# A change to a kernel

A Trainium2 kernel in Tile. Each change is traced through the code before it is run; then its result is given, and at the end why.

## The inputs

From the reference program:

~~~python
D_MODEL = 1024
BATCH = 1
SEQ = 1024
DEPTH = 2
CHUNK = 64
N_A = max(1, DEPTH // 2)
N_B = DEPTH - N_A
GDN_HEADS = 8
GDN_HEAD_DIM = 128
GDN_WIDTH = GDN_HEADS * GDN_HEAD_DIM
CONV_WIDTH = 4
SB_HEADS = 16
SB_HEAD_DIM = 64
SB_WIDTH = SB_HEADS * SB_HEAD_DIM
Q_BLOCK = 128
EPS = 1e-6
kernel_name = "yoco_gdn_stickbreaking_trunk"
_drawn_inputs = setup_inputs
def setup_inputs(seed: int = 0) -> dict:
    key = jax.random.key(seed)
    ks = jax.random.split(key, 24)
    D = D_MODEL
    nrm = lambda k, shape, s: jax.random.normal(k, shape, jnp.float32) * s
    dt = jnp.exp(jax.random.uniform(ks[8], (N_A, GDN_HEADS), minval=np.log(1e-3), maxval=np.log(1e-1)))
    return {
        "x": nrm(ks[0], (BATCH, SEQ, D), 1.0),
        "c": nrm(ks[1], (BATCH, D), 1.0),
        "norm_g": 1.0 + nrm(ks[2], (DEPTH, D), 0.02),
        "w_ada": nrm(ks[3], (DEPTH, D, 3 * D), 0.5 * D ** -0.5),
        "b_ada": nrm(ks[4], (DEPTH, 3 * D), 0.02),
        "w_in_a": nrm(ks[5], (N_A, D, 4 * GDN_WIDTH + 2 * GDN_HEADS), D ** -0.5),
        "conv_w_a": nrm(ks[6], (N_A, CONV_WIDTH, 3 * GDN_WIDTH), CONV_WIDTH ** -0.5),
        "a_log_a": jnp.log(jax.random.uniform(ks[7], (N_A, GDN_HEADS), minval=1.0, maxval=16.0)),
        "dt_bias_a": dt + jnp.log(-jnp.expm1(-dt)),
        "o_gain_a": 1.0 + nrm(ks[9], (N_A, GDN_HEAD_DIM), 0.02),
        "w_out_a": nrm(ks[10], (N_A, GDN_WIDTH, D), GDN_WIDTH ** -0.5),
        "kv_norm_g": 1.0 + nrm(ks[11], (D,), 0.02),
        "w_ada_kv": nrm(ks[12], (D, 2 * D), 0.5 * D ** -0.5),
        "b_ada_kv": nrm(ks[13], (2 * D,), 0.02),
        "w_kv": nrm(ks[14], (D, 2 * SB_WIDTH), D ** -0.5),
        "k_gain": 1.0 + nrm(ks[15], (SB_HEAD_DIM,), 0.02),
        "w_in_b": nrm(ks[16], (N_B, D, 2 * SB_WIDTH), D ** -0.5),
        "q_gain_b": 1.0 + nrm(ks[17], (N_B, SB_HEAD_DIM), 0.02),
        "w_out_b": nrm(ks[18], (N_B, SB_WIDTH, D), SB_WIDTH ** -0.5),
    }
def setup_inputs(seed=0):
    import zlib
    import numpy as np
    out = dict(_drawn_inputs(seed))
    spreads = {}
    factors = {'norm_g': 7.725,
     'b_ada': 2.929,
     'o_gain_a': 8.0,
     'kv_norm_g': 8.0,
     'b_ada_kv': 8.0,
     'k_gain': 8.0,
     'q_gain_b': 8.0}
    for name, (base, spread) in spreads.items():
        noise = np.random.default_rng([zlib.crc32(name.encode()), seed]).standard_normal(out[name].shape)
        drawn = base * np.exp(spread * noise) if base else spread * noise
        out[name] = __import__('jax').numpy.asarray(drawn.astype(out[name].dtype))
    for name, factor in factors.items():
        out[name] = (out[name] * factor).astype(out[name].dtype)
    return out
~~~

## The kernel

This version passes the check below. Parts that the changes do not touch are left out, as marked.

~~~python
from contextlib import ExitStack
import concourse.bass as bass
import concourse.tile as tile
from concourse import mybir
from concourse.masks import make_identity
from concourse._compat import with_exitstack
F32 = mybir.dt.float32
F32R = mybir.dt.float32r
I32 = mybir.dt.int32
AF = mybir.ActivationFunctionType
ALU = mybir.AluOpType
AX = mybir.AxisListType
PSUM = bass.MemoryType.PSUM
# ... lines 14 to 40 left out
):
    nc = tc.nc
    V, S, G, PE = nc.vector, nc.scalar, nc.gpsimd, nc.tensor
    dma = nc.sync.dma_start
    P = 128
    T = x.shape[1]
    D = x.shape[2]
    NT = T // P
    ND = D // P
    HA = 8
    NC = T // P
    NPB = 8
    HD = 64
    TH = T // 512
    xd = x[0]
    od = out[0]
    const = ctx.enter_context(tc.tile_pool(name="const", bufs=1, side="left"))
    wp = ctx.enter_context(tc.tile_pool(name="wp", bufs=2, side="left"))
    dr = ctx.enter_context(tc.tile_pool(name="dr", bufs=1, space=DRAM))
    pj_pool = ctx.enter_context(tc.tile_pool(name="pj", bufs=2, space=PSUM))
# ... lines 61 to 65 left out
    G.affine_select(out=tri, in_=ones, pattern=[[1, P]], base=0, channel_multiplier=-1,
                    compare_op=ALU.is_ge, fill=0.0)
    mske = const.tile([P, P], F32, name="mske")
    G.memset(mske, 0.0)
    G.affine_select(out=mske, in_=mske, pattern=[[1, P]], base=0, channel_multiplier=-1,
                    compare_op=ALU.is_ge, fill=NEG)
# ... lines 72 to 76 left out
        V.tensor_scalar(out=yi, in0=v.bitcast(I32), scalar1=1, scalar2=None, op0=ALU.arith_shift_right)
        V.tensor_scalar(out=yi, in0=yi, scalar1=-1, scalar2=0x5F3759DF, op0=ALU.mult, op1=ALU.add)
        for _ in range(3):
# ... lines 80 to 83 left out
    def mm3(ps, lh, ll, rh, rl, start, stop):
        PE.matmul(ps, lh, rh, start=start, stop=False)
        PE.matmul(ps, lh, rl, start=False, stop=False)
        PE.matmul(ps, ll, rh, start=False, stop=stop)
    NR = 8 * (2 + 6 + 1 + 2) + 1
    xs1 = dr.tile([NT, P, D], F32, name="x1_dram")
    xs2 = dr.tile([NT, P, D], F32, name="x2_dram")
    oTa = dr.tile([HA, P, T], F32, name="oTa_dram")
# ... lines 92 to 98 left out
    ccol = const.tile([P, 96], F32, name="ccol")
# ... lines 100 to 106 left out
    def mod_acc(pool, i, part, n0, wide, raw_bufs):
        src = mod_src[i][:, part * D + n0:part * D + n0 + wide].rearrange("(p k) n -> p k n", k=8)
        acc = pool.tile([P, wide], F32, name="macc", tag="macc", bufs=2 if raw_bufs < 4 else 3)
        for k in range(8):
            raw = pool.tile([P, wide], F32, name="mraw", tag="mraw", bufs=raw_bufs)
            dma(out=raw, in_=src[:, k])
            if k == 0:
                V.tensor_scalar(out=acc, in0=raw, scalar1=cact[:, 0:1], scalar2=None, op0=ALU.mult)
            else:
                V.scalar_tensor_tensor(out=acc, in0=raw, scalar=cact[:, k:k + 1], in1=acc,
                                       op0=ALU.mult, op1=ALU.add)
        return acc
# ... lines 119 to 122 left out
            raw = pool.tile([P, wide], F32, name="mraw", tag="mraw", bufs=raw_bufs)
# ... lines 124 to 126 left out
        S.copy(out=row, in_=pr[:1, :wide])
        return row
    def mod_fin(pool, ps_pool, ps_tag, i, part, accs, j0=0):
        t = pool.tile([P, ND], F32, name="mt", tag="mt", bufs=2)
        pc = ps_pool.tile([P, 512], F32, name="pc", tag=ps_tag)
        nj = accs[0].shape[1] // P
        np_ = accs[0].shape[0]
        js = slice(j0, j0 + nj * len(accs))
        for j in range(nj * len(accs)):
            PE.matmul(pc[:, j0 + j:j0 + j + 1], accs[j // nj][:, (j % nj) * P:(j % nj + 1) * P], ones[:np_, 0:1],
                      start=True, stop=True)
        V.tensor_tensor(out=t[:, js], in0=pc[:, js], in1=badac[i][:, part * 8 + js.start:part * 8 + js.stop],
                        op=ALU.add)
        if part == 0:
            V.tensor_copy(out=mod_sh[i][:, js], in_=t[:, js])
        elif part == 1:
            V.scalar_tensor_tensor(out=mod_gs[i][:, js], in0=t[:, js], scalar=1.0, in1=ngc[i][:, js],
                                   op0=ALU.add, op1=ALU.mult)
        else:
            pr = ps_pool.tile([P, 512], F32, name="pr", tag=ps_tag)
            PE.transpose(pr[:ND, :P], t, ident)
            row = pool.tile([ND, P], F32, name="grow", tag="grow", bufs=1)
            V.tensor_copy(out=row, in_=pr[:ND, :P])
            dma(out=gate_d[i].rearrange("(j p) -> j p", p=P), in_=row)
    def split_w(raw, shape, pool=None, eng=None, copy=None):
        hi = (pool or wp).tile(shape, F32R, name="whi", tag="whi")
        lo = (pool or wp).tile(shape, F32R, name="wlo", tag="wlo")
        (copy or S.copy)(out=hi, in_=raw)
        (eng or G).tensor_tensor(out=lo, in0=raw, in1=hi, op=ALU.subtract)
        return hi, lo
    def load_w(src):
        raw = wp.tile([P, src.shape[0] // P, src.shape[1]], F32, name="wraw", tag="wraw")
        dma(out=raw, in_=src.rearrange("(k p) n -> p k n", p=P))
        return raw
    def wout_raw(raw, w, k, gates):
        dma(out=raw, in_=w[k * P:(k + 1) * P, :])
        for hf in range(2):
            sl = slice(hf * 512, hf * 512 + 512)
            (V if k % 2 == 0 else G).tensor_tensor(out=raw[:, sl], in0=raw[:, sl], in1=gates[hf], op=ALU.mult)
    def wout_split(wo, raw, k):
        w = wo[k // 4][:, :, k % 4]
        S.copy(out=w[:, 0], in_=raw)
        V.tensor_tensor(out=w[:, 1], in0=raw, in1=w[:, 0], op=ALU.subtract)
    def wout_part(wo, w, k, gates):
        raw = wp.tile([P, D], F32, name="wraw", tag="wraw")
        wout_raw(raw, w, k, gates)
        wout_split(wo, raw, k)
    def load_gate(pool, i, tags):
        gates = []
        for hf in range(2):
            g = pool.tile([P, 512], F32, name="gate", tag=tags[hf])
            dma(out=g, in_=gate_d[i:i + 1, hf * 512:hf * 512 + 512].broadcast_to([P, 512]))
            gates.append(g)
        return gates
    def split_o(pool, oT, t, heads, tag, bufs, pool_hl, tags_hl):
        n = heads.stop - heads.start
        of = pool.tile([P, n, P], F32, name="of", tag=tag, bufs=bufs)
        dma(out=of, in_=oT[heads, :, t * P:(t + 1) * P].rearrange("h p t -> p h t"))
        oh = pool_hl.tile([P, n, P], F32R, name="oh", tag=tags_hl[0], bufs=2)
        ol = pool_hl.tile([P, n, P], F32R, name="ol", tag=tags_hl[1], bufs=2)
        S.copy(out=oh, in_=of)
        V.tensor_tensor(out=ol, in0=of, in1=oh, op=ALU.subtract)
        return oh, ol
    def out_proj(o, wo, heads, hf, resid, dst):
        sl = slice(hf * 512, (hf + 1) * 512)
        ps = pj_pool.tile([P, 512], F32, name="pj", tag="pj")
# ... lines 193 to 198 stand in the diff
    gA = [const.tile([P, HA, NC], F32, name=f"gA{i}") for i in range(4)]
    gcum, kdc, etot, beta = gA
    psA_stack = ctx.enter_context(ExitStack())
    wk_pool = psA_stack.enter_context(tc.tile_pool(name="wk", bufs=2, space=PSUM))
    dd_pool = psA_stack.enter_context(tc.tile_pool(name="dd", bufs=1, space=PSUM))
    ch_pool = psA_stack.enter_context(tc.tile_pool(name="ch", bufs=2, space=PSUM))
    o_pool = psA_stack.enter_context(tc.tile_pool(name="op", bufs=1, space=PSUM))
    with tc.tile_pool(name="st", bufs=2, side="right", reuse_waits="tile") as st:
        craw = st.tile([P, 8], F32, name="craw", bufs=1)
        dma(out=craw, in_=c[0].rearrange("(p k) -> p k", k=8))
        S.activation(out=cact, in_=craw, func=AF.Silu)
        vrow = st.tile([NR, P], F32, name="vrow", bufs=1)
        dma(out=vrow[0:16], in_=norm_g.rearrange("l (j p) -> (l j) p", p=P))
        dma(out=vrow[16:64], in_=b_ada.rearrange("l (j p) -> (l j) p", p=P))
        dma(out=vrow[64:72], in_=kv_norm_g.rearrange("(j p) -> j p", p=P))
        dma(out=vrow[72:88], in_=b_ada_kv.rearrange("(j p) -> j p", p=P))
        dma(out=vrow[88:89], in_=o_gain_a)
        crow = st.tile([96, P], F32, name="crow", bufs=1)
        dma(out=crow, in_=conv_w_a[0].rearrange("w (j p) -> (w j) p", p=P))
        pv = wk_pool.tile([P, 512], F32, name="pv", tag="wk")
        PE.transpose(pv[:, 0:NR], vrow, ident[:NR, :NR])
        PE.transpose(pv[:, 128:224], crow, ident[:96, :96])
        V.tensor_copy(out=vcol, in_=pv[:, 0:NR])
        V.tensor_copy(out=ccol, in_=pv[:, 128:224])
        ss = st.tile([P, NT], F32, name="ss", bufs=1)
        xss = [st.tile([P, D], F32, name="xt", tag="xt", bufs=8) for _ in range(NT)]
        def load_x(hf):
            for t in range(hf * 4, hf * 4 + 4):
                dma(out=xss[t], in_=xd[t * P:(t + 1) * P, :])
        def norm_x(hf):
            xs = xss[hf * 4:hf * 4 + 4]
            for i in range(4):
                junk = st.tile([P, D], F32, name="junk", tag="junk")
                S.activation(out=junk, in_=xs[i], func=AF.Square, accum_out=ss[:, hf * 4 + i:hf * 4 + i + 1])
            vv = st.tile([P, 4], F32, name="vv")
            V.tensor_scalar(out=vv, in0=ss[:, hf * 4:hf * 4 + 4], scalar1=1.0 / D, scalar2=EPS,
                            op0=ALU.mult, op1=ALU.add)
# ... lines 236 to 253 left out
        for hf in range(TH):
            norm_x(hf)
        for n0 in (0, 512):
# ... lines 257 to 269 left out
        G.affine_select(out=sel, in_=sel, pattern=[[0, 4], [-1, 4], [0, 8]], base=0, channel_multiplier=1,
                        compare_op=ALU.not_equal, fill=1.0)
        G.memset(diag, 0.0)
        G.affine_select(out=diag, in_=diag, pattern=[[4, 8], [-1, 32]], base=0, channel_multiplier=1,
                        compare_op=ALU.not_equal, fill=1.0)
# ... lines 275 to 277 left out
        V.tensor_copy(out=tinit.rearrange("p r i -> p (r i)"), in_=pi[:, :256])
    def project(hi, lo, src, hf):
        n = hi.shape[2]
        ps = pj_pool.tile([P, 512], F32, name="pj", tag="pj")
        for k in range(ND):
            mm3(ps[:n], hi[:, k], lo[:, k], src[hf][:, 0, k], src[hf][:, 1, k], k == 0, k == ND - 1)
        return ps
    with tc.tile_pool(name="gt", bufs=1, side="right", reuse_waits="tile") as gt:
        hi, lo = w_first[0]
        ba = gt.tile([16, T], F32, name="ba")
        for hf in range(TH):
            ps = project(hi, lo, hT, hf)
            S.copy(out=ba[:, hf * 512:hf * 512 + 512], in_=ps[:16])
        pb = wk_pool.tile([P, 512], F32, name="pb", tag="wk")
        for cc in range(NC):
# ... lines 293 to 295 left out
        dma(out=alb[:, 0, :], in_=a_log_a.broadcast_to([P, HA]))
        dma(out=alb[:, 1, :], in_=dt_bias_a.broadcast_to([P, HA]))
        S.activation(out=beta, in_=pbv[:, 0:8, :], func=AF.Sigmoid)
        y = gt.tile([P, HA, NC], F32, name="gy")
        V.tensor_tensor(out=y, in0=pbv[:, 8:16, :], in1=alb[:, 1, :][:, :, None].broadcast_to([P, HA, NC]),
                        op=ALU.add)
        u = gt.tile([P, HA, NC], F32, name="gu")
        V.scalar_tensor_tensor(out=u, in0=y, scalar=-1.0, in1=y, op0=ALU.mult, op1=ALU.min)
        S.activation(out=u, in_=u, func=AF.Exp)
        ea = gt.tile([P, HA], F32, name="ea")
        S.activation(out=ea, in_=alb[:, 0, :], func=AF.Exp)
        w1 = gt.tile([P, HA, NC], F32, name="gw1")
        S.activation(out=w1, in_=u, func=AF.Ln, bias=1.0)
        sr = gt.tile([P, HA, NC], F32, name="gsr")
        coef = [-1.0 / 6, 1.0 / 5, -1.0 / 4, 1.0 / 3, -1.0 / 2, 1.0]
        V.tensor_scalar(out=sr, in0=u, scalar1=coef[0], scalar2=coef[1], op0=ALU.mult, op1=ALU.add)
        for cf in coef[2:]:
            V.tensor_tensor(out=sr, in0=sr, in1=u, op=ALU.mult)
            V.tensor_scalar(out=sr, in0=sr, scalar1=cf, scalar2=None, op0=ALU.add)
        V.tensor_tensor(out=sr, in0=sr, in1=u, op=ALU.mult)
        mk = gt.tile([P, HA, NC], F32, name="gmk")
        V.tensor_scalar(out=mk, in0=u, scalar1=0.02, scalar2=None, op0=ALU.is_lt)
        V.tensor_tensor(out=sr, in0=sr, in1=w1, op=ALU.subtract)
        V.tensor_tensor(out=sr, in0=sr, in1=mk, op=ALU.mult)
        V.tensor_tensor(out=w1, in0=w1, in1=sr, op=ALU.add)
        V.scalar_tensor_tensor(out=w1, in0=y, scalar=0.0, in1=w1, op0=ALU.max, op1=ALU.add)
        V.scalar_tensor_tensor(out=w1, in0=w1, scalar=-1.0, in1=ea[:, :, None].broadcast_to([P, HA, NC]),
                               op0=ALU.mult, op1=ALU.mult)
        pg = wk_pool.tile([P, 512], F32, name="pgc", tag="wk")
        w1f = w1.rearrange("p h c -> p (h c)")
        PE.matmul(pg[:, 0:64], tri, w1f, start=True, stop=True)
        PE.matmul(pg[:, 64:128], ones, w1f, start=True, stop=True)
        f = lambda a: a.rearrange("p h c -> p (h c)")
        V.tensor_copy(out=f(gcum), in_=pg[:, 0:64])
        V.tensor_tensor(out=f(kdc), in0=pg[:, 64:128], in1=f(gcum), op=ALU.subtract)
        S.activation(out=f(etot), in_=pg[:, 64:128], func=AF.Exp)
        S.activation(out=f(kdc), in_=f(kdc), func=AF.Exp)
        pgt = wk_pool.tile([P, 512], F32, name="pgt", tag="wk")
        PE.transpose(pgt[:64, :P], f(gcum), ident)
        gT = gt.tile([64, P], F32, name="gT")
        V.tensor_copy(out=gT, in_=pgt[:64, :P])
# ... lines 337 to 358 stand in the diff
    for i in range(2):
# ... lines 360 to 373 stand in the diff
                pt = wk_pool.tile([P, 4, P], F32, name="ptk", tag="wk")
                for i in range(4):
                    cc = hf * 4 + i
                    PE.transpose(pt[:, i], qk[:, a, cc * P:(cc + 1) * P], ident)
                cs = slice(hf * 4, hf * 4 + 4)
                S.activation(out=sq, in_=pt, func=AF.Square)
                V.tensor_reduce(out=n2[:, a, cs], in_=sq, op=ALU.add, axis=AX.X)
# ... lines 381 to 406 stand in the diff
                for ii in range(2):
                    cc = hf * 4 + i + ii
                    sl = slice(cc * P, (cc + 1) * P)
                    PE.matmul(pg[:, ii], qk[:, 1, sl], qk[:, :, sl], start=True, stop=True)
                c2 = slice(hf * 4 + i, hf * 4 + i + 2)
# ... lines 412 to 424 stand in the diff
            dma(out=nd[b].rearrange("c r i -> r c i"), in_=nm[bs, :, bs])
        bf = gp.tile([P, 1024], F32, name="bf", tag="bf")
        for b in range(4):
            dma(out=bf[32 * b:32 * b + 32, :],
                in_=nd[b].rearrange("(a c) r i -> a c (r i)", a=1).broadcast_to([4, NC, 1024]))
        tt = gp.tile([P, 8, 32], F32, name="tt", tag="tt")
        G.tensor_copy(out=tt, in_=tinit)
        tmp = gp.tile([P, 8, 32], F32, name="ttmp", tag="ttmp")
        for j in range(31):
            nr, ni = j // 4 + 1, 31 - j
            V.tensor_tensor(out=tmp[:, :nr, :ni],
                            in0=bf[:, None, j * 32 + j + 1:j * 32 + 32].broadcast_to([P, nr, ni]),
                            in1=tt[:, :nr, j:j + 1].broadcast_to([P, nr, ni]), op=ALU.mult)
            V.tensor_tensor(out=tt[:, :nr, j + 1:], in0=tt[:, :nr, j + 1:], in1=tmp[:, :nr, :ni],
                            op=ALU.subtract)
        ud = dr.tile([4, 8, 4, NC, 32], F32, name="ud", tag="ud", bufs=2)
        U = Us[h % 2]
        for b in range(4):
# ... lines 443 to 472 stand in the diff
            for i in range(4):
                cc = hf * 4 + i
# ... lines 475 to 483 stand in the diff
            V.transpose(out=tb[bs, :, c0:c0 + 32], in_=U[bs, :, bs])
        blk = [slice(32 * b, 32 * b + 32) for b in range(4)]
        py = dd_pool.tile([P, NC, 32], F32, name="py", tag="dd")
        for a in (0, 2):
            for cc in range(NC):
                PE.matmul(py[blk[a + 1], cc], nm[blk[a], cc, blk[a + 1]], tb[blk[a], cc, 0:32],
                          start=True, stop=True)
# ... lines 491 to 496 stand in the diff
        for a in (0, 2):
            for cc in range(NC):
                PE.matmul(pu[blk[a], cc], y1[blk[a + 1], cc], U[blk[a + 1], cc, blk[a + 1]],
                          start=True, stop=True)
        V.tensor_scalar(out=tb[blk[1], :, 0:32], in0=pu[blk[1]], scalar1=-1.0, scalar2=None, op0=ALU.mult)
# ... lines 502 to 518 stand in the diff
        for hf in range(TH):
            po = o_pool.tile([P, 4, P], F32, name="po", tag="po")
            for i in range(4):
                cc = hf * 4 + i
                sl = slice(cc * P, (cc + 1) * P)
                if St is None:
                    yt = vn[:, cc]
                else:
                    pp = ch_pool.tile([P, P], F32, name="pp", tag="ch")
                    PE.matmul(pp, qk[:, 1, sl], St, start=True, stop=True)
# ... lines 529 to 538 stand in the diff
                    Sn = gp.tile([P, P], F32, name="Sn", tag="Sn", bufs=3)
                    if St is None:
                        V.tensor_copy(out=Sn, in_=pS)
                    else:
                        V.scalar_tensor_tensor(out=Sn, in0=St, scalar=etot[:, h, cc:cc + 1], in1=pS,
                                               op0=ALU.mult, op1=ALU.add)
# ... lines 545 to 553 stand in the diff
            so = gp.tile([P, 4], F32, name="so", tag="so")
            for i in range(4):
                sqo = gp.tile([P, P], F32, name="sqo", tag="sqo")
                S.activation(out=sqo, in_=osb[:, i], func=AF.Square, accum_out=so[:, i:i + 1])
            qe = gp.tile([P, 4], F32, name="qe", tag="qe")
            V.tensor_scalar(out=qe, in0=n2[:, 0, cs], scalar1=EPS, scalar2=EPS * P, op0=ALU.add, op1=ALU.mult)
# ... lines 560 to 612 stand in the diff
    ol = wp.tile([P, 2, 2, P], F32R, name="ol", tag="wlo")
    for t, tags in ((0, ("wraw", "wlo")), (1, ("whi", None))):
        xr = wp.tile([P, D], F32, name="xr", tag=tags[0])
        dma(out=xr, in_=xs1[t])
        dma(out=of[:, t], in_=oTa[rest, :, t * P:(t + 1) * P].rearrange("h p t -> p h t"))
        S.copy(out=oh[:, t], in_=of[:, t])
        V.tensor_tensor(out=ol[:, t], in0=of[:, t], in1=oh[:, t], op=ALU.subtract)
        x2 = wp.tile([P, D], F32, name="x2", tag=tags[1]) if tags[1] else None
        early[t] = xr, (oh[:, t], ol[:, t]), x2
# ... lines 622 to 624 left out
    hkT = xsp.tile([P, 2, ND, T], F32R, name="hkT")
    kp_ = kv_stack.enter_context(tc.tile_pool(name="kvp", bufs=2, side="right", reuse_waits="tile"))
    def x4(shape, dtype, name):
        return kp_.tile(shape, dtype, name=name, tag="x4", bufs=8)
    def rest_of_a(t):
        x2 = None
        if t in early:
            xr, o, x2 = early[t]
        else:
            o = split_o(kp_, oTa, t, rest, "of", 2, kp_, ("oh", "ol"))
            xr = x4([P, D], F32, "xr")
            dma(out=xr, in_=xs1[t])
# ... lines 637 to 643 stand in the diff
        V.tensor_scalar(out=sv, in0=sv, scalar1=1.0 / D, scalar2=EPS, op0=ALU.mult, op1=ALU.add)
        rs = rsqrt(kp_, sv, 1, "rsb")
        V.tensor_scalar(out=x2, in0=x2, scalar1=rs, scalar2=None, op0=ALU.mult)
        yield
        ts_ = slice(t * P, (t + 1) * P)
        for kk in range(0, ND, 4):
            pt = wk_pool.tile([P, 4, P], F32, name="ptx", tag="wk")
            for i in range(4):
                PE.transpose(pt[:, i], x2[:, (kk + i) * P:(kk + i + 1) * P], ident)
            xh = kp_.tile([P, 4, P], F32, name="xh", tag="x2k", bufs=5)
            S.copy(out=xh, in_=pt)
            dma(out=xhT[kk:kk + 4, :, ts_].rearrange("k p t -> p k t"), in_=xh)
            ht = kp_.tile([P, 4, P], F32, name="htk", tag="x2k", bufs=5)
            for i in range(4):
                V.tensor_scalar(out=ht[:, i], in0=xh[:, i], scalar1=mod_gs[2][:, kk + i:kk + i + 1],
                                scalar2=mod_sh[2][:, kk + i:kk + i + 1], op0=ALU.mult, op1=ALU.add)
            S.copy(out=hkT[:, 0, kk:kk + 4, ts_], in_=ht)
            G.tensor_tensor(out=hkT[:, 1, kk:kk + 4, ts_], in0=ht, in1=hkT[:, 0, kk:kk + 4, ts_],
                            op=ALU.subtract)
    lo_, up_ = slice(0, 64), slice(64, 128)
    gain = kp_.tile([P, 3, HD], F32, name="gain", bufs=1)
    dma(out=gain[:, 0], in_=q_gain_b.broadcast_to([P, HD]))
    dma(out=gain[:, 1], in_=k_gain.rearrange("(a d) -> a d", a=1).broadcast_to([P, HD]))
    V.tensor_tensor(out=gain[:, 2], in0=gain[:, 0], in1=gain[:, 1], op=ALU.mult)
    hT = [bigp.tile([P, 2, ND, 512], F32R, name="hbT", tag=f"big{hf}") for hf in range(TH)]
    def kv_weights(n):
        c0 = n * 256
        parts = []
        for k0 in (0, 4):
            raw = load_w(w_kv[k0 * P:(k0 + 4) * P, c0:c0 + 256])
            if k0 == 0:
                parts.append(split_w(raw, [P, 4, 256], None, V))
            else:
                hi, lo = x4([P, 4, 256], F32R, "kwh"), x4([P, 4, 256], F32R, "kwl")
                S.copy(out=hi, in_=raw)
                V.tensor_tensor(out=lo, in0=raw, in1=hi, op=ALU.subtract)
                parts.append((hi, lo))
        return parts
    def kv_half(n, parts, hf):
        c0 = n * 256
        kv = x4([P, 4, 256], F32, "kv")
        n2 = kp_.tile([P, 4, 4], F32, name="n2b", tag="n2b") if n < 4 else None
        for t in range(4):
            ps = pj_pool.tile([P, 512], F32, name="pj", tag="pj")
            sl = slice((hf * 4 + t) * P, (hf * 4 + t + 1) * P)
            for k in range(ND):
                hi, lo = parts[k // 4]
# ... lines 691 to 693 left out
            if n < 4:
                sq = kp_.tile([P, 256], F32, name="sqb", tag="sqb", bufs=1)
# ... lines 696 to 701 left out
        n2 = n2.rearrange("p t g -> p (t g)")
        V.tensor_scalar(out=n2, in0=n2, scalar1=1.0 / HD, scalar2=EPS, op0=ALU.mult, op1=ALU.add)
        rn = rsqrt(kp_, n2, 16, "rnb")
        kg = kv.rearrange("p t (g d) -> p (t g) d", d=HD)
        V.tensor_tensor(out=kg, in0=kg, in1=rn[:, :, None].broadcast_to([P, 16, HD]), op=ALU.mult)
        V.tensor_tensor(out=kg, in0=kg, in1=gain[:, 2:3, :].broadcast_to([P, 16, HD]), op=ALU.mult)
# ... lines 708 to 716 left out
        dma(out=xh, in_=xhT[n])
        S.activation(out=xh, in_=xh, func=AF.Identity, scale=mod_gs[1][:, n:n + 1], bias=mod_sh[1][:, n:n + 1])
        for hf in range(TH):
# ... lines 720 to 739 left out
    with tc.manual_schedule(engines={PE.engine}):
# ... lines 741 to 743 left out
        for _ in kv:
# ... lines 745 to 750 left out
    bp = ctx.enter_context(tc.tile_pool(name="bp", bufs=1, side="right", reuse_waits="tile"))
# ... lines 752 to 759 left out
    G.affine_select(out=mskf, in_=mskf, pattern=[[-1, P]], base=0, channel_multiplier=1,
                    compare_op=ALU.is_gt, fill=NEG)
    V.tensor_copy(out=maskr[:, 0], in_=ident)
    V.tensor_copy(out=maskr[:, 1], in_=mskf)
# ... lines 764 to 769 left out
    Kh, vt, Qs, rq, nrq, sz, oT, bts = {}, {}, {}, {}, {}, {}, {}, {}
    def load_k(p, e):
        hr = halves[e]
        Kh[p, e] = kh = bp.tile([P, T], F32R, name="Kh", tag="Kh", bufs=2)
        for hf in range(TH):
            ts_ = slice(hf * 512, hf * 512 + 512)
# ... lines 776 to 783 left out
        dma(out=vf, in_=vd[:, :, p * P + e * HD:p * P + (e + 1) * HD])
        V.tensor_copy(out=v2[:, :, 0], in_=vf)
        G.tensor_tensor(out=v2[:, :, 1], in0=vf, in1=v2[:, :, 0], op=ALU.subtract)
    def project_steps(hi, lo, hf):
        ps = pj_pool.tile([P, 512], F32, name="pj", tag="pj")
        for k in range(ND):
            mm3(ps, hi[:, k], lo[:, k], hT[hf][:, 0, k], hT[hf][:, 1, k], k == 0, k == ND - 1)
            if k == 5 and sqs:
                norms(*next(iter(sqs)))
            if k < ND - 1:
                yield
        return ps
    n2, sqs = {}, {}
    def norms(p, hf):
        pn = pj_pool.tile([P, 4, 2], F32, name="pn", tag="pj")
        sq = sqs.pop((p, hf))
        for t in range(4):
            PE.matmul(pn[:, t], sq[:, t * P:(t + 1) * P], bones, start=True, stop=True)
        V.tensor_scalar(out=n2[p][:, hf * 8:hf * 8 + 8], in0=pn.rearrange("p t e -> p (t e)"), scalar1=1.0 / HD,
                        scalar2=EPS, op0=ALU.mult, op1=ALU.add)
# ... lines 804 to 811 left out
    def stage_q(p):
        q0, q1 = Qs[p, 0], Qs[p, 1] = [bp.tile([P, T], F32R, name="Qs", tag="Qs", bufs=4) for _ in range(2)]
        hi, lo = split_w(load_w(w_in_b[0][:, p * P:(p + 1) * P]), [P, ND, P], None, G, V.tensor_copy)
        n2[p] = bp.tile([P, 16], F32, name="n2q", tag="n2q", bufs=2)
        for hf in range(TH):
            ps = yield from project_steps(hi, lo, hf)
            ts_ = slice(hf * 512, hf * 512 + 512)
            sqs[p, hf] = sq = bp.tile([P, 512], F32, name="sqq", tag="sqq", bufs=1)
            S.activation(out=sq, in_=ps, func=AF.Square)
            S.copy(out=q0[lo_, ts_], in_=ps[lo_])
            S.copy(out=q1[up_, ts_], in_=ps[up_])
            V.tensor_tensor(out=q0[up_, ts_], in0=ps[lo_], in1=q0[lo_, ts_], op=ALU.subtract)
            V.tensor_tensor(out=q1[lo_, ts_], in0=ps[up_], in1=q1[up_, ts_], op=ALU.subtract)
            yield
    def stage_z(p):
        hi, lo = split_w(load_w(w_in_b[0][:, D + p * P:D + (p + 1) * P]), [P, ND, P], None, G, V.tensor_copy)
        for hf in (1, 0):
            ps = yield from project_steps(hi, lo, hf)
            sz[p, hf] = s = bp.tile([P, 512], F32, name="szb", tag="szb", bufs=3)
# ... lines 831 to 853 left out
        V.tensor_tensor_scan(out=kr, data0=kr, data1=kr, initial=1.0, op0=ALU.mult, op1=ALU.bypass)
        G.tensor_tensor(out=bt[:, :n - 1], in0=bt[:, :n - 1], in1=kp[:, 1:n], op=ALU.mult)
        yield
    def turn(p, e, g, j0):
# ... lines 858 to 860 left out
        last = j0 == 2 * g
# ... lines 862 to 865 left out
        S.copy(out=wh[:, :nb], in_=pt[:, :nb])
        V.tensor_tensor(out=wl[:, :nb], in0=pt[:, :nb], in1=wh[:, :nb], op=ALU.subtract)
        return wh, wl
    def gather(u, p, e, g, j0, w):
        wh, wl = w
        nj = 2 * g + 2
        last = j0 + 2 == nj
        for jj in range(2):
            j = j0 + jj
            ql = 1 if last and jj == 1 else 0
            sl = slice(2 * jj, 2 * jj + 2 - ql)
            dst = pa[:, u % 2, ql * P:256]
# ... lines 878 to 880 left out
        if last:
# ... lines 882 to 884 left out
            hr, xr = halves[e], halves[1 - e]
# ... lines 886 to 891 left out
    def projections():
        for p in range(NPB):
            if p > 0:
                yield from stage_z(p - 1)
            yield from stage_q(p)
        yield from stage_z(NPB - 1)
    def out_steps(wo, t):
        of = bp.tile([P, ND, P], F32, name="of", tag="Qs", bufs=4)
        dma(out=of[:, :NPB - 1], in_=oTb[:, :, t * P:(t + 1) * P].rearrange("h p t -> p h t"))
        xr = bp.tile([P, D], F32, name="xr2", tag="bt", bufs=BTB)
        dma(out=xr, in_=xs2[t])
        oh = wp.tile([P, ND, P], F32R, name="oh", tag="whi")
        ol = wp.tile([P, ND, P], F32R, name="ol", tag="wlo")
        o = oT[NPB - 1, t // 2][:, t % 2 * P:t % 2 * P + P]
        for d, r in ((slice(0, NPB - 1), of[:, :NPB - 1]), (NPB - 1, o)):
            S.copy(out=oh[:, d], in_=r)
            V.tensor_tensor(out=ol[:, d], in0=r, in1=oh[:, d], op=ALU.subtract)
        for hf in range(2):
            sl = slice(hf * 512, (hf + 1) * 512)
            ps = pj_pool.tile([P, 512], F32, name="pj", tag="pj")
            for k in range(ND):
                w = wo[k // 4][:, :, k % 4, sl]
                mm3(ps, oh[:, k], ol[:, k], w[:, 0], w[:, 1], k == 0, k == ND - 1)
                if k < ND - 1:
                    yield
            V.tensor_tensor(out=xr[:, sl], in0=ps, in1=xr[:, sl], op=ALU.add)
            dma(out=od[t * P:(t + 1) * P, sl], in_=xr[:, sl])
            yield
    def out_all():
        wo = [bigp.tile([P, 2, 4, D], F32R, name="wo", tag=f"big{1 - i}") for i in range(2)]
        gates = load_gate(bp, 1, ("sqq", "ktl"))
        for k in range(ND):
            wout_part(wo, w_out_b[0], k, gates)
            yield
# ... lines 926 to 934 stand in the diff
    for p, e, g in units:
        starts.append(pos)
        for j0 in range(0, 2 * g + 2, 2):
            last = j0 == 2 * g
            turns.append((pos, (p, e, g, j0)))
            pos += 384 if last else 512
        ends.append(pos)
    half, total = pos // NPB // 2, pos
    def do_turn(k):
        turned[k] = turn(*k)
    for i, (x, k) in enumerate(turns):
        at(x, do_turn, k)
        u = units.index(k[:3])
        y = turns[i + LAG][0] + 1 if i + LAG < len(turns) else total + 600 * (i + LAG - len(turns))
        at(y + (FD if k[3] == 0 else 0), lambda u, k: gather(u, *k, turned.pop(k)), u, k)
    prev = -1e9
    for i, (p, e, t) in enumerate(tiles):
# ... lines 952 to 955 left out
        for b in range(t // 4 + 1):
            prev = max(prev + 1, lead + 150 * b)
            at(prev, next, w)
    proj, fin = projections(), out_all()
    step = 2 * half / 32
    for i in range(22):
        at(-1e6 + i, next, proj)
    n = 32 * NPB - 22
    for i in range(n):
        at((i + 22 - 16) * step - AHEAD - SLACK, next, proj, None)
    for p in range(NPB):
        x = 2 * half * p
        at(x - half - AHEAD + 900 if p else -2e6, load_k, p, 0)
        at(x - half + 1500 if p else -2e6 + 1, load_v, p, 0)
        at(x - AHEAD + 900 if p else -2e6 + 2, load_k, p, 1)
# ... lines 971 to 975 left out
    with tc.manual_schedule(engines={nc.tensor.engine}):
        for _, _, fn, args in sorted(steps, key=lambda s: s[:2]):
# ... lines 978 to 981 left out
def kernel(**inputs):
# ... lines 983 to 988 left out
    arrays, args = {}, []
    for name in _INS:
        a = _np.ascontiguousarray(inputs[name])
        arrays[f"in_{name}_dram"] = a
        args.append(nc.dram_tensor(f"in_{name}_dram", a.shape, _mybir.dt.from_np(a.dtype), kind="ExternalInput").ap())
    for i, (shape, dtype) in enumerate(_OUTS):
        dt = _mybir.dt.from_np(_np.dtype(dtype))
        args.append(nc.dram_tensor(f"out_{i}_dram", shape, dt, kind="ExternalOutput").ap())
# ... lines 997 to 1001 left out
~~~

## The check

Each version is built for the chip and then run in the instruction-level simulator with its race detector on. The run must end, and the outputs must be finite and agree with the reference within bounds. A version can fail by a data race, a semaphore race, a deadlock, NaN or inf, wrong values, a read of memory that it has not written, or a refusal by the build. The simulator fills memory that was never written with NaN and refuses most reads of bytes that still belong to an earlier tile. Tile gives a tile its slot at its first write; tiles of one tag take their slots in the order in which the code first writes them, while other ready work may be reordered; a deadlock over slots is found when the kernel is built.

## Change 1, to the kernel above

~~~diff
--- before.py
+++ after.py
@@ -193,6 +193,8 @@
         for i, k in enumerate(range(heads.start, heads.stop)):
             w = wo[k // 4][:, :, k % 4, sl]
             mm3(ps, o[0][:, i], o[1][:, i], w[:, 0], w[:, 1], i == 0, k == heads.stop - 1)
+            if k < heads.stop - 1:
+                yield
         V.tensor_tensor(out=dst, in0=ps, in1=resid, op=ALU.add)
     bigp = ctx.enter_context(tc.tile_pool(name="bigp", bufs=1, side="left"))
     hT = [bigp.tile([P, 2, ND, 512], F32R, name="hT", tag=f"big{hf}") for hf in range(TH)]
@@ -337,22 +339,31 @@
         dma(out=gTd, in_=gT)
     gdn_stack = ctx.enter_context(ExitStack())
     gp = gdn_stack.enter_context(tc.tile_pool(name="gp", bufs=1, side="right", reuse_waits="tile"))
+    def project_steps(hi, lo, hf):
+        ps = pj_pool.tile([P, 512], F32, name="pj", tag="pj")
+        for k in range(ND):
+            mm3(ps, hi[:, k], lo[:, k], hT[hf][:, 0, k], hT[hf][:, 1, k], k == 0, k == ND - 1)
+            if k < ND - 1:
+                yield
+        return ps
     def conv_silu(h, part, dst, beside=None):
         j = part * 8 + h
         hi, lo = w_first[1] if j == 0 else split_w(load_w(w_in_a[0][:, j * P:(j + 1) * P]), [P, ND, P])
         xp = gp.tile([P, 3 + T], F32, name="xp", tag="xp", bufs=2)
         G.memset(xp[:, 0:3], 0.0)
         for hf in range(TH):
-            ps = project(hi, lo, hT, hf)
+            ps = yield from project_steps(hi, lo, hf)
             sl = slice(hf * 512, hf * 512 + 512)
             S.copy(out=xp[:, 3 + hf * 512:515 + hf * 512], in_=ps)
             S.activation(out=dst[:, sl], in_=ps, func=AF.Copy, scale=ccol[:, 72 + j:73 + j])
+            if hf == TH - 1:
+                for w in range(3):
+                    V.scalar_tensor_tensor(out=dst, in0=xp[:, w:w + T], scalar=ccol[:, 24 * w + j:24 * w + j + 1],
+                                           in1=dst, op0=ALU.mult, op1=ALU.add)
+                S.activation(out=dst, in_=dst, func=AF.Silu)
+            yield
             if beside:
-                beside(hf)
-        for w in range(3):
-            V.scalar_tensor_tensor(out=dst, in0=xp[:, w:w + T], scalar=ccol[:, 24 * w + j:24 * w + j + 1],
-                                   in1=dst, op0=ALU.mult, op1=ALU.add)
-        S.activation(out=dst, in_=dst, func=AF.Silu)
+                yield from beside(hf)
     tb = gp.tile([P, NC, 64], F32, name="tb")
     G.memset(tb, 0.0)
     Us = []
@@ -360,14 +371,39 @@
         U = gp.tile([P, NC, P], F32, name=f"U{i}")
         G.memset(U, 0.0)
         Us.append(U)
-    BESIDE = ()
     mods = [(0, 2), (2, 1), (2, 0), (1, 1), (1, 0), (1, 2)]
-    def stage_qk(h):
-        qk = gp.tile([P, 2, T], F32, name="qk", tag="qk", bufs=3)
-        conv_silu(h, 0, qk[:, 0])
-        conv_silu(h, 1, qk[:, 1])
-        n2 = gp.tile([P, 2, NC], F32, name="n2", tag="n2", bufs=2)
-        kdec = gp.tile([P, NC, P], F32, name="kdec", tag="kdec", bufs=2)
+    sts = [{} for _ in range(HA)]
+    def stage_q(h):
+        sts[h]["qk"] = gp.tile([P, 2, T], F32, name="qk", tag="qk", bufs=3)
+        yield from conv_silu(h, 0, sts[h]["qk"][:, 0])
+    def stage_k(h):
+        yield from conv_silu(h, 1, sts[h]["qk"][:, 1])
+    def stage_vz(h, together):
+        st = sts[h]
+        st["vT"] = vT = gp.tile([P, T], F32, name="vT", tag="vT")
+        st["szs"] = szs = []
+        wz = []
+        def silu_z(hf):
+            if not wz:
+                wz.extend(split_w(load_w(w_in_a[0][:, (24 + h) * P:(25 + h) * P]), [P, ND, P]))
+            ps = yield from project_steps(*wz, hf)
+            if h < HA - 1:
+                sz = gp.tile([P, 512], F32, name="sz", tag="sz", bufs=3)
+            else:
+                sz = gp.tile([P, 512], F32, name="szl", tag="mraw", bufs=2)
+            S.activation(out=sz, in_=ps, func=AF.Silu)
+            szs.append(sz)
+            yield
+        if together:
+            yield from conv_silu(h, 2, vT, silu_z)
+        else:
+            yield from conv_silu(h, 2, vT)
+            st["z"] = silu_z
+    def stage_n(h):
+        st = sts[h]
+        qk = st["qk"]
+        st["n2"] = n2 = gp.tile([P, 2, NC], F32, name="n2", tag="n2", bufs=2)
+        st["kdec"] = kdec = gp.tile([P, NC, P], F32, name="kdec", tag="kdec", bufs=2)
         for a in range(2):
             for hf in range(TH):
                 sq = gp.tile([P, 4, P], F32, name="sq", tag="sq")
@@ -381,26 +417,29 @@
                 if a == 1:
                     V.tensor_tensor(out=kdec[:, cs], in0=pt,
                                     in1=kdc[:, h, cs][:, :, None].broadcast_to([P, 4, P]), op=ALU.mult)
+                if (a, hf) != (1, 1):
+                    yield
         nf = gp.tile([P, NC], F32, name="nf", tag="nf", bufs=2)
         V.tensor_scalar(out=nf, in0=n2[:, 1], scalar1=EPS, scalar2=None, op0=ALU.add)
         rk = rsqrt(gp, nf, NC, "rk")
-        nk = gp.tile([P, NC], F32, name="nk", tag="nk", bufs=2)
+        st["nk"] = nk = gp.tile([P, NC], F32, name="nk", tag="nk", bufs=2)
         V.tensor_tensor(out=nk, in0=nf, in1=rk, op=ALU.mult)
-        b2 = gp.tile([P, NC], F32, name="b2", tag="b2", bufs=2)
+        st["b2"] = b2 = gp.tile([P, NC], F32, name="b2", tag="b2", bufs=2)
         V.tensor_tensor(out=b2, in0=rk, in1=rk, op=ALU.mult)
         V.tensor_tensor(out=b2, in0=b2, in1=beta[:, h], op=ALU.mult)
-        attn = gp.tile([P, NC, P], F32, name="attn", tag="attn", bufs=2)
-        nm = gp.tile([P, NC, P], F32, name="nm", tag="nm", bufs=2)
+    def stage_g(h):
+        st = sts[h]
+        qk, b2 = st["qk"], st["b2"]
+        st["attn"] = attn = gp.tile([P, NC, P], F32, name="attn", tag="attn", bufs=2)
+        st["nm"] = nm = gp.tile([P, NC, P], F32, name="nm", tag="nm", bufs=2)
         for hf in range(TH):
-            cs = slice(hf * 4, hf * 4 + 4)
             gb = gp.tile([P, 4, P], F32, name="gb", tag="gb")
             dma(out=gb, in_=gTd[h * NC + hf * 4:h * NC + hf * 4 + 4, :].rearrange("c t -> (c t)")
                 .partition_broadcast(P).rearrange("p (c t) -> p c t", t=P))
             e1 = gp.tile([P, 4, P], F32, name="e1", tag="e1")
-            e2 = gp.tile([P, 4, P], F32, name="e2", tag="e2")
             for i in range(4):
-                V.scalar_tensor_tensor(out=e1[:, i], in0=gb[:, i], scalar=gcum[:, h, hf * 4 + i:hf * 4 + i + 1], in1=mske,
-                                       op0=ALU.subtract, op1=ALU.add)
+                V.scalar_tensor_tensor(out=e1[:, i], in0=gb[:, i], scalar=gcum[:, h, hf * 4 + i:hf * 4 + i + 1],
+                                       in1=mske, op0=ALU.subtract, op1=ALU.add)
             S.activation(out=e1, in_=e1, func=AF.Exp)
             for i in range(0, 4, 2):
                 pg = wk_pool.tile([P, 2, 2, P], F32, name="pgr", tag="wk")
@@ -412,13 +451,16 @@
                 V.tensor_tensor(out=attn[:, c2], in0=pg[:, :, 0], in1=e1[:, i:i + 2], op=ALU.mult)
                 for ii in range(2):
                     cc = hf * 4 + i + ii
-                    V.scalar_tensor_tensor(out=nm[:, cc], in0=pg[:, ii, 1], scalar=b2[:, cc:cc + 1], in1=e1[:, i + ii],
-                                           op0=ALU.mult, op1=ALU.mult)
-            S.activation(out=gb, in_=gb, func=AF.Exp)
-            gbf = gb.rearrange("p c t -> p (c t)")
-            ts_ = slice(hf * 512, hf * 512 + 512)
-            V.tensor_tensor(out=qk[:, 1, ts_], in0=qk[:, 1, ts_], in1=gbf, op=ALU.mult)
-            G.tensor_tensor(out=qk[:, 0, ts_], in0=qk[:, 0, ts_], in1=gbf, op=ALU.mult)
+                    V.scalar_tensor_tensor(out=nm[:, cc], in0=pg[:, ii, 1], scalar=b2[:, cc:cc + 1],
+                                           in1=e1[:, i + ii], op0=ALU.mult, op1=ALU.mult)
+                if i == 2:
+                    S.activation(out=gb, in_=gb, func=AF.Exp)
+                    gbf = gb.rearrange("p c t -> p (c t)")
+                    ts_ = slice(hf * 512, hf * 512 + 512)
+                    V.tensor_tensor(out=qk[:, 1, ts_], in0=qk[:, 1, ts_], in1=gbf, op=ALU.mult)
+                    G.tensor_tensor(out=qk[:, 0, ts_], in0=qk[:, 0, ts_], in1=gbf, op=ALU.mult)
+                if (hf, i) != (1, 2):
+                    yield
         nd = dr.tile([4, NC, 32, 32], F32, name="nd", tag="nd", bufs=2)
         for b in range(4):
             bs = slice(32 * b, 32 * b + 32)
@@ -443,30 +485,11 @@
             bs = slice(32 * b, 32 * b + 32)
             dma(out=ud[b].rearrange("r m c i -> (m c) r i"), in_=tt[bs])
             dma(out=U[bs, :, bs], in_=ud[b].rearrange("r m c i -> (r m) c i"))
-        return dict(qk=qk, kdec=kdec, n2=n2, nk=nk, b2=b2, attn=attn, nm=nm, U=U)
-    def stage_v(h, st):
-        st["vT"] = vT = gp.tile([P, T], F32, name="vT", tag="vT")
-        st["szs"] = szs = []
-        wz = []
-        def silu_z(hf):
-            if not wz:
-                wz.extend(split_w(load_w(w_in_a[0][:, (24 + h) * P:(25 + h) * P]), [P, ND, P]))
-            ps = project(*wz, hT, hf)
-            if h < HA - 1:
-                sz = gp.tile([P, 512], F32, name="sz", tag="sz", bufs=3)
-            else:
-                sz = gp.tile([P, 512], F32, name="szl", tag="mraw", bufs=2)
-            S.activation(out=sz, in_=ps, func=AF.Silu)
-            szs.append(sz)
-        if h in BESIDE:
-            conv_silu(h, 2, vT, silu_z)
-        else:
-            conv_silu(h, 2, vT)
-            silu_z(0)
-            silu_z(1)
-    def stage_vt(h, st):
+        st["U"] = U
+    def stage_vt(h):
+        st = sts[h]
         nk, vT = st["nk"], st["vT"]
-        vn = gp.tile([P, NC, P], F32, name="vn", tag="vn")
+        st["vn"] = vn = gp.tile([P, NC, P], F32, name="vn", tag="vn")
         for hf in range(TH):
             cs = slice(hf * 4, hf * 4 + 4)
             pt = wk_pool.tile([P, 4, P], F32, name="ptv", tag="wk")
@@ -475,9 +498,10 @@
                 PE.transpose(pt[:, i], vT[:, cc * P:(cc + 1) * P], ident)
             V.tensor_tensor(out=vn[:, cs], in0=pt, in1=nk[:, cs][:, :, None].broadcast_to([P, 4, P]),
                             op=ALU.mult)
-        st["vn"] = vn
-    def stage_d(h, st):
-        U, nm = st["U"], st["nm"]
+            if hf == 0:
+                yield
+    def stage_d(h):
+        U, nm = sts[h]["U"], sts[h]["nm"]
         for b in range(3):
             bs = slice(32 * b, 32 * b + 32)
             c0 = 32 * (b % 2)
@@ -491,6 +515,7 @@
         y1 = gp.tile([P, NC, 32], F32, name="y1", tag="y1")
         for a in (0, 2):
             S.copy(out=y1[blk[a + 1]], in_=py[blk[a + 1]])
+        yield
         pu = dd_pool.tile([P, NC, 32], F32, name="pu", tag="dd")
         for cc in range(NC):
             PE.matmul(pu[blk[1], cc], U[blk[1], cc, blk[1]], y1[blk[1], cc], start=True, stop=True)
@@ -502,17 +527,20 @@
         for a in (0, 2):
             V.tensor_scalar(out=U[blk[a], :, blk[a + 1]], in0=pu[blk[a]], scalar1=-1.0, scalar2=None,
                             op0=ALU.mult)
+        yield
         lo_, up_ = slice(0, 64), slice(64, 128)
         py = dd_pool.tile([P, NC, 64], F32, name="py2", tag="dd")
         for cc in range(NC):
             PE.matmul(py[up_, cc], nm[lo_, cc, up_], tb[lo_, cc], start=True, stop=True)
         y2 = gp.tile([P, NC, 64], F32, name="y2", tag="y2")
         S.copy(out=y2[up_], in_=py[up_])
+        yield
         pu = dd_pool.tile([P, NC, 64], F32, name="pu2", tag="dd")
         for cc in range(NC):
             PE.matmul(pu[lo_, cc], y2[up_, cc], U[up_, cc, up_], start=True, stop=True)
         V.tensor_scalar(out=U[lo_, :, up_], in0=pu[lo_], scalar1=-1.0, scalar2=None, op0=ALU.mult)
-    def stage_c(h, st):
+    def stage_c(h):
+        st = sts[h]
         qk, kdec, b2, attn, U, vn, n2, szs = (st[i] for i in ("qk", "kdec", "b2", "attn", "U", "vn", "n2", "szs"))
         St = None
         osbs = []
@@ -529,10 +557,12 @@
                     yt = gp.tile([P, P], F32, name="yt", tag="yt", bufs=2)
                     V.tensor_tensor(out=yt, in0=vn[:, cc], in1=pp, op=ALU.subtract)
                     PE.matmul(po[:, i], qk[:, 0, sl], St, start=True, stop=False)
+                    yield
                 pw = ch_pool.tile([P, P], F32, name="pw", tag="ch")
                 PE.matmul(pw, U[:, cc], yt, start=True, stop=True)
                 vv = gp.tile([P, P], F32, name="vv", tag="vv", bufs=2)
                 V.tensor_scalar(out=vv, in0=pw, scalar1=b2[:, cc:cc + 1], scalar2=None, op0=ALU.mult)
+                yield
                 if cc < NC - 1:
                     pS = ch_pool.tile([P, P], F32, name="pS", tag="ch")
                     PE.matmul(pS, kdec[:, cc], vv, start=True, stop=True)
@@ -545,9 +575,12 @@
                 PE.matmul(po[:, i], attn[:, cc], vv, start=St is None, stop=True)
                 if cc < NC - 1:
                     St = Sn
+                if i < 3:
+                    yield
             osb = gp.tile([P, 4, P], F32, name="osb", tag="osb", bufs=2)
             S.copy(out=osb, in_=po)
             osbs.append(osb)
+            yield
         for hf in range(TH):
             cs = slice(hf * 4, hf * 4 + 4)
             osb = osbs[hf]
@@ -560,53 +593,89 @@
             V.scalar_tensor_tensor(out=so, in0=so, scalar=1.0 / P, in1=qe, op0=ALU.mult, op1=ALU.add)
             ro = rsqrt(gp, so, 4, "ro")
             V.tensor_tensor(out=osb, in0=osb, in1=ro[:, :, None].broadcast_to([P, 4, P]), op=ALU.mult)
+            yield
             pt = ch_pool.tile([P, 4, P], F32, name="pto", tag="ch")
             for i in range(4):
                 PE.transpose(pt[:, i], osb[:, i], ident)
             V.scalar_tensor_tensor(out=szs[hf], in0=pt.rearrange("p a b -> p (a b)"), scalar=ogain,
                                    in1=szs[hf], op0=ALU.mult, op1=ALU.mult)
             dma(out=oTa[h, :, hf * 512:hf * 512 + 512], in_=szs[hf])
-    pend = None
-    sts = {0: stage_qk(0)}
+    first, rest = slice(0, HA - 2), slice(HA - 2, HA)
+    wo = []
+    def first_heads():
+        for t in range(NT):
+            o = split_o(gp, oTa, t, first, "xp", 2, wp, ("whi", "wlo"))
+            for hf, tag in ((0, "e1"), (1, "y2")):
+                sl = slice(hf * 512, hf * 512 + 512)
+                xr = gp.tile([P, 512], F32, name="xra", tag=tag)
+                dma(out=xr, in_=xd[t * P:(t + 1) * P, sl])
+                xp_ = gp.tile([P, 512], F32, name="xpa", tag="macc", bufs=2)
+                yield from out_proj(o, wo, first, hf, xr, xp_)
+                dma(out=xs1[t, :, sl], in_=xp_)
+                yield
+    def load_out():
+        gates = load_gate(gp, 0, ("sq", "gb"))
+        wpair = gp.tile([P, 2, D], F32, name="wpair", tag="qk", bufs=3)
+        raws = [wp.tile([P, D], F32, name="wraw", tag="wraw") for _ in range(2)] + [wpair[:, 0], wpair[:, 1]]
+        for k in range(4):
+            wout_raw(raws[k], w_out_a[0], k, gates)
+        wo.extend(bigp.tile([P, 2, 4, D], F32R, name="wo", tag=f"big{i}") for i in range(2))
+        for k in range(4):
+            wout_split(wo, raws[k], k)
+        for k in range(4, ND):
+            wout_part(wo, w_out_a[0], k, gates)
+    def stream():
+        yield from stage_q(0)
+        yield from stage_k(0)
+        for h in range(HA):
+            last = h == HA - 1
+            yield from stage_vz(h, last)
+            if not last:
+                yield from stage_q(h + 1)
+                yield from stage_k(h + 1)
+                for hf in range(TH):
+                    yield from sts[h]["z"](hf)
+    steps = []
+    def at(pos, fn, *args):
+        steps.append((pos, len(steps), fn, args))
+    def run(pos, gap, gen, n):
+        for i in range(n):
+            at(pos + gap * i, next, gen, None)
+    LQ, LG, D0, DS, VT, C0, CS, LO = 9.3, 2, 30.3, 2, 25.3, 38.3, 2, 4
+    proj = stream()
+    N = 32 + 64 * HA - 32
+    for i in range(N):
+        at(i, next, proj, None)
+    cend = -1
     for h in range(HA):
-        if h + 1 < HA:
-            sts[h + 1] = stage_qk(h + 1)
-        if pend is not None:
-            mod_fin(gp, wk_pool, "wk", *pend)
-            pend = None
-        if h < HA - 1:
-            stage_v(h, sts[h])
-        stage_vt(h, sts[h])
-        if h == HA - 2:
-            stage_v(HA - 1, sts[HA - 1])
-        if h == HA - 1:
-            gates = load_gate(gp, 0, ("sq", "gb"))
-            wpair = gp.tile([P, 2, D], F32, name="wpair", tag="qk", bufs=3)
-            raws = [wp.tile([P, D], F32, name="wraw", tag="wraw") for _ in range(2)] + [wpair[:, 0], wpair[:, 1]]
-            for k in range(4):
-                wout_raw(raws[k], w_out_a[0], k, gates)
-            wo = [bigp.tile([P, 2, 4, D], F32R, name="wo", tag=f"big{i}") for i in range(2)]
-            for k in range(4):
-                wout_split(wo, raws[k], k)
-            for k in range(4, 6):
-                wout_part(wo, w_out_a[0], k, gates)
-        stage_d(h, sts[h])
-        stage_c(h, sts.pop(h))
+        b = 32 + 64 * h
+        q0 = b - 48 if h else 0
+        n, g = stage_n(h), stage_g(h)
+        run(q0 + 16 + LQ, 1, n, 2)
+        run(q0 + 32 + LQ, 1, n, 2)
+        run(q0 + 32 + LQ + 2, LG, g, 4)
+        late = 16 if h == 0 else 0
+        run(max(b + VT, cend + 2), 1, stage_vt(h), 2)
+        run(b + D0 + late, DS, stage_d(h), 4)
+        c0 = max(b + C0 + late, cend)
+        c = stage_c(h)
+        run(c0, CS, c, 23)
+        cend = c0 + 23 * CS
+        run(cend + LO, 2, c, 2)
         if h < len(mods):
             i, part = mods[h]
-            pend = (i, part, [mod_acc(gp, i, part, n0, 512, 2) for n0 in (0, 512)])
-    for k in range(6, ND):
-        wout_part(wo, w_out_a[0], k, gates)
-    first, rest = slice(0, HA - 2), slice(HA - 2, HA)
-    for t in range(NT):
-        o = split_o(gp, oTa, t, first, "xp", 2, wp, ("whi", "wlo"))
-        for hf, tag in ((0, "e1"), (1, "e2")):
-            sl = slice(hf * 512, hf * 512 + 512)
-            xr = gp.tile([P, 512], F32, name="xra", tag=tag)
-            dma(out=xr, in_=xd[t * P:(t + 1) * P, sl])
-            xp_ = gp.tile([P, 512], F32, name="xpa", tag="macc", bufs=2)
-            out_proj(o, wo, first, hf, xr, xp_)
-            dma(out=xs1[t, :, sl], in_=xp_)
+            def mod_a(i=i, part=part):
+                accs = [mod_acc(gp, i, part, n0, 512, 2) for n0 in (0, 512)]
+                yield
+                mod_fin(gp, wk_pool, "wk", i, part, accs)
+            m = mod_a()
+            run(b + 10, 60, m, 2)
+    at(N - 0.5, load_out)
+    fh = first_heads()
+    run(N, 1, fh, NT * 2 * (first.stop - first.start))
+    with tc.manual_schedule(engines={PE.engine}):
+        for _, _, fn, args in sorted(steps, key=lambda s: s[:2]):
+            fn(*args)
     early = {}
     of = wp.tile([P, 2, 2, P], F32, name="of", tag="wraw")
     oh = wp.tile([P, 2, 2, P], F32R, name="oh", tag="whi")
@@ -637,7 +706,8 @@
         x2 = x2 or x4([P, D], F32, "x2")
         for hf in range(2):
             sl = slice(hf * 512, hf * 512 + 512)
-            out_proj(o, wo, rest, hf, xr[:, sl], x2[:, sl])
+            for _ in out_proj(o, wo, rest, hf, xr[:, sl], x2[:, sl]):
+                pass
         G.dma_start(out=xs2[t], in_=x2)
         sv = kp_.tile([P, 1], F32, name="sv", tag="sv")
         S.activation(out=xr, in_=x2, func=AF.Square, accum_out=sv)
@@ -926,9 +996,7 @@
         for g in GS:
             for t in (2 * g, 2 * g + 1):
                 yield from out_steps(wo, t)
-    steps = []
-    def at(pos, fn, *args):
-        steps.append((pos, len(steps), fn, args))
+    steps.clear()
     turned = {}
     starts, ends, turns = [], [], []
     pos = 0
~~~

### Trace

1. Hunks in order.
- `out_proj`: becomes a generator, yielding between its `k` trips (PSUM tag `pj`).
- New `project_steps`; `conv_silu` becomes a generator (tags `xp`, `pj`).
- `BESIDE` goes; `stage_q`, `stage_k`, `stage_vz`, `stage_n` and `stage_g` replace `stage_qk` and `stage_v`; tag `e2` goes.
- `stage_vt`, `stage_d` and `stage_c` gain yields (tags `wk`, `dd`, `ch`, `po`, `vn`, `osb`).
- The head loop becomes positions in `steps`, run under `manual_schedule` for PE; weight loading moves to `load_out`, and heads 0 to 5 of the output projection to `first_heads`.
- `rest_of_a` drains `out_proj`; the later `steps`/`at` become `steps.clear()`.

2. `stream` count. One projection half gives 7 yields plus one after its evacuation, so 8; a conv gives 16. Start: 16 + 16 = 32. Heads 0 to 6: `vz` 16, `q` 16, `k` 16, `z` 16 = 64. Head 7 with `together`: 32. The total is 32 + 448 + 32 = 512, and `N = 32 + 64 * HA - 32` is 512. The 512th `next` lands on the last yield, after `szs.append(sz)`. Nothing is lost.

3. `stage_n` and `stage_g`. `n` yields 3 times and gets 2 + 2 calls. Head 0: calls at 25.3, 26.3, 41.3, 42.3; q is finished at step 15 and k at step 31. `g` yields 3 times and gets 4 calls, from 43.3, after `st["b2"]` is set at 42.3. For head h ≥ 1, `n` runs at b-22.7, b-21.7, b-6.7 and b-5.7 and `g` at b-4.7 to b+1.3, with k done at b-17. The inputs exist at each call.

4. `stage_vt` and `stage_d`. One yield and 2 calls; three yields and 4 calls. Head 0: vt at 57.3, d at 78.3 to 84.3, c from 86.3, `cend` 132.3. Head 1: vt at max(121.3, 134.3) and c at max(134.3, 132.3), the same number. Does c read `st["vn"]` before vt sets it? In doubles, both sums round the same tie at the same unit and agree, and `steps` then sorts by insertion index; `run(... stage_vt(h), 2)` precedes c. `st["vn"] = vn` now also stands before the loop. The second vt call, at 135.3, precedes c's use of chunk 4.

5. Slots under the fixed PE order.
- `vT` has one slot: head 1 writes from about 103 and vt(0) ends at 58.3; head 2 writes from about 167 and vt(1) ends at 135.3.
- `vn`: vt(1) starts at 134.3, after c(0)'s chunk steps.
- `sz` has 3 slots: head 0 fills at 87 and 95, head 1 at 151 and 159, c(0)'s tail falls at 136.3 and 138.3.
- `n2` has 2 slots: head 2's first write is traced at 137.3, head 0's last read at 138.3. Does that close a cycle? The last read is `V.tensor_scalar(out=qe, in0=n2[:, 0, cs]...`, a vector instruction needing `osb` values already evacuated; it does not need the later transposes, so it can run and free the slot.
- `qk` has 3 slots: head 3 first writes near 183, head 0 is done by 132.3.

No cycle appears among the printed lines.

6. `stage_c` count. Chunk 0 has `St is None`, so it skips the `pp` yield: it yields after `vv` and at `if i < 3`, giving 2. Chunks 1 and 2 give 3 each. Chunk 3 yields after `yt`, after `vv` and, in place of the `i < 3` one, after `osbs.append(osb)`: 3. Half 0 is 11, half 1 is 12, together 23. So `run(c0, CS, c, 23)` stops exactly after the second `osbs.append`. That much agrees with its constant.

7. The tail of `stage_c`. `for hf in range(TH)` computes `so`, `qe`, `ro`, scales `osb`, then has a new `yield`, then the transposes, `szs[hf]` and `dma(out=oTa[h, :, hf * 512:hf * 512 + 512], in_=szs[hf])`. `run(cend + LO, 2, c, 2)` gives two more calls. Call 24: half 0 up to its yield. Call 25: half 0's transposes and its `oTa` store, then half 1's scaling up to its yield. Half 1's transposes and store need call 26. Does anything make it? `c` is rebound by the next head, no other printed line advances it, and discarding a suspended generator does not run the statements after its yield. The tail has three segments and gets two calls.

8. Consequence. For every head, `oTa[h, :, 512:1024]` has no writer. `oTa = dr.tile([HA, P, T], ...)` is a DRAM tile and no printed line initialises it; the one store into it is the one in `stage_c`. The old version called `stage_c` to its end, storing both halves.

9. Readers. `first_heads` calls `split_o(gp, oTa, t, first, ...)`, whose DMA reads `oT[heads, :, t * P:(t + 1) * P]`. For t = 0 to 3 these are columns 0 to 511, written. For t = 4 the columns are 512 to 639, which nothing writes in any head. Later `rest_of_a` reads heads 6 and 7 for t = 4 to 7 likewise. The unwritten bytes hold NaN. No schedule changes this, since the store is never emitted.

10. `first_heads` and `load_out`. `out_proj` over 6 heads gives 5 yields, plus one after the store: 6 per half, 96 over 8 tiles, matching `NT * 2 * (first.stop - first.start)`; the last call does reach the last `xs1` store. `load_out` at 511.5 follows the last projection at 511, so `big0`/`big1` pass on after the last `hT` read. `y2` as `xra` is first written from step 518, after d(7)'s use at 514.3 to 516.3. `of` needs 768 floats in an `xp` slot of 1027.

11. `mod_a` has one yield and two calls, at b+10 and b+70, before the next at b+74; `macc` keeps two tiles. `rest_of_a` drains the generator with `for _ in out_proj(...)`. New operands keep their engines and memories: PE writes PSUM, and GpSimd works only on SBUF. The Trainium skill, on PSUM, has the accumulation flags act per bank and quadrant; `po`'s per-chunk start and stop order stays as it was, because the other work that the yields let in writes only the other banks' tags.

12. Weighing. The call counts for `stream`, `n`, `g`, `vt`, `d`, `first_heads` and `mod_a` close. The one for `c` is short by one, certain on every schedule: half of `oTa` is read without having been written. The build has no evident reason to stop, so the first failure expected is the read of the never-written half, with NaN downstream as its visible form. NaN reported as such is the nearest alternative, a slot deadlock a distant third.

Verdict before the run: it reads memory that it has not written, or goes out of bounds (chance of passing: 3 in 100).

### Result

The version produced NaN or inf.

~~~text
NonfiniteError: oTa_dram_83 has 98304 nan elements, 100%
~~~

## Trying a fix

Step 7 found this fault. The 98304 NaN elements of `oTa_dram_83` are 6 × 128 × 128: the six heads and 128 columns of one `first_heads` read at `t = 4`, wholly in the half never stored. `run(cend + LO, 2, c, 2)` must make three calls.

~~~diff
--- before.py
+++ after.py
@@ -662,5 +662,5 @@
         run(c0, CS, c, 23)
         cend = c0 + 23 * CS
-        run(cend + LO, 2, c, 2)
+        run(cend + LO, 2, c, 3)
         if h < len(mods):
             i, part = mods[h]
~~~

The 26th call emits half 1's transposes and `oTa` store. Heads 0 to 5 finish by 444.3, before `first_heads` at 512; head 7 finishes at 572.3, before the later readers. The new call holds `osb` and `sz` two steps longer; head 1 first needs those slots from about 151, after head 0's 140.3. The extra `ch` tile is evacuated at once. A fault in left-out lines or a slot cycle remains the main risk. Chance of passing: 88 in 100.

The patched version passed the check.

The pass confirms that the third call finishes the tail; the patched version was not run on a chip. The patch cures the fault and gives up nothing. Yielding only for `hf == 0` would also fit two calls.

"holds `osb` and `sz` two steps longer" is false for `sz`: head 0's second tile, filled at 95, previously had no tail use. "from about 151" is early: head 1 first reuses an `sz` slot at 159 and an `osb` slot at 154.3.

## Why change 1 failed

The deciding rule is Python's, and the code shows it: a suspended generator does not run the statements after its `yield`, and a build emits only what was run. Before the change a plain `stage_c` call ran to its end, which protected the closing stores. A chip would be harmed as well: it would project whatever that DRAM held (not run).

The trace in hindsight. Steps 6 to 9 decided it and hold: the yield count, the two-call tail, the missing store and the very read at t = 4. Step 12 ranked an unwritten read first "with NaN downstream as its visible form"; the run was classed as NaN or inf on the DRAM tile itself, which step 12 had put second. The fault was the predicted one, but the verdict line named another class. The simulator ran, so the slot deadlock that steps 5 and 12 left open did not stop the build; the patched version's pass shows none with the third call either, and no second fault that this check sees. Step 5 misdescribes the last read of `n2`: the only tensor input of the `qe` line is `n2`, not `osb`; that the read needs none of the later transposes holds. Step 5 rested partly on left-out lines, as it said with "among the printed lines"; step 12's "no evident reason to stop" about the build was a guess that the run bore out.

To carry over. When a function becomes a generator driven by a fixed number of `next` calls, count its yields to the last statement: a generator with n remaining yields and code after the last one needs n + 1 calls, or that code never runs and whatever it would emit is missing.
